# A change to a kernel

A Trainium2 kernel in Tile. Each change is traced through the code before it is run; then its result is given, and at the end why.

## The inputs

From the reference program:

~~~python
D_MODEL = 1024
BATCH = 1
SEQ = 1024
DEPTH = 2
EPS_RMS = 1e-6
EPS_LN = 1e-5
W_CONV = D_MODEL
CONV_K = 31
W_POOL = D_MODEL
POOL_WINDOWS = (2, 4, 8, 16)
POOL_GROUPS = len(POOL_WINDOWS)
POOL_GW = W_POOL // POOL_GROUPS
W_EVEN_IN = 3 * W_CONV + 2 * W_POOL
W_EVEN_MIX = W_CONV + W_POOL
LRU_HEADS = 12
LRU_HD = 128
W_LRU = LRU_HEADS * LRU_HD
LRU_CONV_K = 4
LRU_C = 8.0
N_EVEN = (DEPTH + 1) // 2
N_ODD = DEPTH // 2
kernel_name = "hybrid_conv_pool_rglru_trunk"
_drawn_inputs = setup_inputs
def setup_inputs(seed: int = 0) -> dict:
    key = jax.random.key(seed)
    ks = iter(jax.random.split(key, 32))
    f32 = jnp.float32
    def nrm(shape, scale):
        return jax.random.normal(next(ks), shape, f32) * scale
    x = jax.random.normal(next(ks), (BATCH, SEQ, D_MODEL), f32)
    a0 = jax.random.uniform(next(ks), (N_ODD, W_LRU), f32, 0.9, 0.999)
    s = a0 ** (1.0 / LRU_C)
    lru_lambda = jnp.log(s) - jnp.log1p(-s)
    return {
        "x": x,
        "norm_even": 1.0 + nrm((N_EVEN, D_MODEL), 0.02),
        "w_in_even": nrm((N_EVEN, D_MODEL, W_EVEN_IN), D_MODEL ** -0.5),
        "conv_a_w": nrm((N_EVEN, CONV_K, W_CONV), CONV_K ** -0.5),
        "conv_a_b": nrm((N_EVEN, W_CONV), 0.01),
        "ln_a_g": 1.0 + nrm((N_EVEN, W_CONV), 0.02),
        "ln_a_b": nrm((N_EVEN, W_CONV), 0.01),
        "pool_w": nrm((N_EVEN, POOL_GROUPS, POOL_GW, POOL_GW), POOL_GW ** -0.5),
        "pool_b": nrm((N_EVEN, POOL_GROUPS, POOL_GW), 0.01),
        "pool_scale": 1.0 + nrm((N_EVEN, W_POOL), 0.1),
        "w_out_even": nrm((N_EVEN, W_EVEN_MIX, D_MODEL), W_EVEN_MIX ** -0.5),
        "norm_odd": 1.0 + nrm((N_ODD, D_MODEL), 0.02),
        "w_in_odd": nrm((N_ODD, D_MODEL, 2 * W_LRU), D_MODEL ** -0.5),
        "conv_c_w": nrm((N_ODD, LRU_CONV_K, W_LRU), LRU_CONV_K ** -0.5),
        "conv_c_b": nrm((N_ODD, W_LRU), 0.01),
        "w_rg": nrm((N_ODD, LRU_HEADS, LRU_HD, LRU_HD), LRU_HD ** -0.5),
        "b_rg": nrm((N_ODD, W_LRU), 0.01),
        "w_ig": nrm((N_ODD, LRU_HEADS, LRU_HD, LRU_HD), LRU_HD ** -0.5),
        "b_ig": nrm((N_ODD, W_LRU), 0.01),
        "lru_lambda": lru_lambda,
        "w_out_odd": nrm((N_ODD, W_LRU, D_MODEL), W_LRU ** -0.5),
        "final_norm": 1.0 + nrm((D_MODEL,), 0.02),
    }
def setup_inputs(seed=0):
    import zlib
    import numpy as np
    out = dict(_drawn_inputs(seed))
    spreads = {}
    factors = {'norm_even': 4.422,
     'conv_a_b': 8.0,
     'ln_a_g': 8.0,
     'ln_a_b': 32.417,
     'pool_b': 8.0,
     'norm_odd': 6.427,
     'b_rg': 64.0,
     'b_ig': 51.345,
     'final_norm': 7.475,
     'conv_c_b': 8.0}
    for name, (base, spread) in spreads.items():
        noise = np.random.default_rng([zlib.crc32(name.encode()), seed]).standard_normal(out[name].shape)
        drawn = base * np.exp(spread * noise) if base else spread * noise
        out[name] = __import__('jax').numpy.asarray(drawn.astype(out[name].dtype))
    for name, factor in factors.items():
        out[name] = (out[name] * factor).astype(out[name].dtype)
    return out
~~~

## The kernel

This version passes the check below.

~~~python
from collections import deque
from contextlib import ExitStack
import concourse.bass as bass
import concourse.tile as tile
from concourse import mybir
from concourse.masks import make_identity
from concourse._compat import with_exitstack
F32 = mybir.dt.float32
F32R = mybir.dt.float32r
AF = mybir.ActivationFunctionType
ALU = mybir.AluOpType
P = 128
T = 1024
D = 1024
H = 512
NK = D // P
NT = T // P
NL = 12
CONV_K = 31
WINS = (2, 4, 8, 16)
EPS_RMS = 1e-6
EPS_LN = 1e-5
MM_US = 0.2155
TICK = 2
class Flow:
    def __init__(self, nc):
        self.nc = nc
        self.pe = 0.0
        self.dve = 0.0
        self.live = []
        self.done = set()
        self.back = deque()
        self.groups = 0
        self.busy = False
    def spawn(self, gen, delay=0):
        def body():
            for _ in range(delay):
                yield
            yield from gen
        g = body()
        self.live.append(g)
        return g
    def step(self, g):
        try:
            next(g)
        except StopIteration:
            self.live.remove(g)
            self.done.add(id(g))
    def need(self, g):
        while any(g is x for x in self.live):
            self.step(g)
    def fill(self, all_=False):
        while self.back and (all_ or self.dve < self.pe):
            self.back.popleft()()
    def tick(self):
        if self.busy:
            return
        self.busy = True
        for g in list(self.live):
            if any(g is x for x in self.live):
                self.step(g)
        self.fill()
        self.busy = False
    def mm(self, cols):
        self.pe += MM_US * cols / 512
    def group(self):
        if self.busy:
            return
        self.groups += 1
        if self.groups % TICK == 0:
            self.tick()
class Vec:
    def __init__(self, flow, eng):
        self.flow, self.eng = flow, eng
    def __getattr__(self, name):
        f = getattr(self.eng, name)
        def call(**kw):
            n = 1
            for s in kw["out"].shape[1:]:
                n *= s
            us = 0.07 + n / 960 * (0.62 if name in ("tensor_scalar", "tensor_copy") else 1.0)
            self.flow.dve = max(self.flow.dve, self.flow.pe - 2.0) + us
            return f(**kw)
        return call
@with_exitstack
def kernel_body(
    ctx: ExitStack,
    tc: tile.TileContext,
    x, norm_even, w_in_even, conv_a_w, conv_a_b, ln_a_g, ln_a_b, pool_w, pool_b, pool_scale,
    w_out_even, norm_odd, w_in_odd, conv_c_w, conv_c_b, w_rg, b_rg, w_ig, b_ig, lru_lambda,
    w_out_odd, final_norm, out,
):
    nc = tc.nc
    flow = Flow(nc)
    act, dve = nc.scalar, Vec(flow, nc.vector)
    spawn, need = flow.spawn, flow.need
    x, out = x[0], out[0]
    w_in_even, w_out_even, pool_w = w_in_even[0], w_out_even[0], pool_w[0]
    w_in_odd, w_out_odd = w_in_odd[0], w_out_odd[0]
    w_rg, w_ig = w_rg[0], w_ig[0]
    const = ctx.enter_context(tc.tile_pool(name="const", bufs=1))
    main = ctx.enter_context(tc.tile_pool(name="main", bufs=1))
    wpool = ctx.enter_context(tc.tile_pool(name="wpool", bufs=2))
    psum = ctx.enter_context(tc.tile_pool(name="psum", bufs=4, space=bass.MemoryType.PSUM))
    dram = ctx.enter_context(tc.tile_pool(name="dram", bufs=1, space=bass.MemoryType.DRAM))
    ctx.enter_context(tc.manual_schedule())
    def h_tile(name, dt=F32):
        return main.tile([P, T], dt, tag="h", bufs=16, name=name)
    def y_tile(name, dt=F32):
        return main.tile([P, T], dt, tag="y", bufs=16, name=name)
    def t_tile(name, dt=F32, shape=(P, T)):
        return main.tile(list(shape), dt, tag="t", bufs=9, name=name)
    def p_tile(name, dt=F32):
        return main.tile([P, T + 16], dt, tag="p", bufs=3, name=name)
    def new_ps(name):
        return psum.tile([P, T], F32, tag="ps", name=name)
    def f32(ap):
        return ap.bitcast(F32)
    def qs(q):
        return slice(q * H, (q + 1) * H)
    def blk(j):
        return slice(j * P, (j + 1) * P)
    def halves(hi, lo):
        return [(hi[:, qs(q)], lo[:, qs(q)]) for q in range(2)]
    def split(src, hi, lo):
        act.copy(out=hi, in_=src)
        yield
        dve.tensor_tensor(out=lo, in0=src, in1=f32(hi), op=ALU.subtract)
    def mm(ps, a, b, start, stop):
        nc.tensor.matmul(out=ps, lhsT=a, rhs=b, start=start, stop=stop)
        flow.mm(b.shape[-1])
    def mm3(ps, a, b, start, stop):
        mm(ps, a[0], b[0], start, False)
        mm(ps, a[1], b[0], False, False)
        mm(ps, a[0], b[1], False, stop)
        flow.group()
    def transpose(ps, src, idn):
        nc.tensor.transpose(out=ps, in_=src, identity=idn)
        flow.mm(256)
    stream = []
    def ask(name, src, a, b, where="w"):
        stream.append((name, src, a, b, where))
    def col_block(w, col):
        return w[:, col:col + P].rearrange("(k p) n -> p k n", p=P)
    def row_block(w, row, n, cols):
        return w[row:row + n * P, cols].rearrange("(k p) n -> p k n", p=P)
    PASSES = ((0, 1, 2), (3, 4, 5), (6, 7))
    def plan():
        order_a = []
        for g in range(4):
            i, j = 2 * g, 2 * g + 1
            order_a += [("glu", i), ("val", i), ("glu", j), ("val", j), ("bv", i), ("bv", j),
                        ("bg", i), ("pool", g), ("bg", j)]
        order_a += [("ag", i) for i in range(NK)]
        base = {"val": 0, "glu": D, "ag": 2 * D, "bv": 3 * D, "bg": 4 * D}
        for kind, i in order_a:
            if kind == "pool":
                ask(f"pw{i}", [pool_w[i].rearrange("(k p) e -> p k e", p=P)], 2, 256)
            else:
                ask(f"{kind}{i}", [col_block(w_in_even, base[kind] + i * P)], NK, P)
        for dts in PASSES:
            for k in range(0, 16, 2):
                row = k * P + D if k < 8 else (k - 8) * P
                ask(f"wo{dts[0]}_{k}", [row_block(w_out_even, row, 2, slice(dts[0] * P, (dts[-1] + 1) * P))],
                    2, len(dts) * P)
                if 2 <= k < 2 + 2 * len(dts):
                    d = dts[k // 2 - 1]
                    ask(f"xr{d}", [x[:, blk(d)].rearrange("(j p) n -> p j n", p=P)], NT, P, "h")
        order_c = [("X", 0), ("X", 1), ("X", 2), ("R", 0), ("G", 0), ("R", 1)]
        for i in range(3, NL):
            order_c += [("X", i), ("G", i - 2), ("R", i - 1)]
        order_c += [("G", NL - 2), ("R", NL - 1), ("G", NL - 1)]
        for kind, i in order_c:
            if kind == "R":
                if i % 2 == 0:
                    ask(f"rg{i}", [w[i:i + 2].rearrange("a p n -> p a n") for w in (w_rg, w_ig)], 4, P, "p")
            else:
                ask(f"{kind}{i}", [col_block(w_in_odd, i * P + (NL * P if kind == "G" else 0))], NK, P)
        for dh in range(2):
            for k in range(0, NL, 2):
                ask(f"wf{dh}_{k}", [row_block(w_out_odd, k * P, 2, qs(dh))], 2, H)
        return order_a, order_c
    order_a, order_c = plan()
    w_state = {"next": 0, "loaded": 0}
    w_raw, w_view, w_gen = {}, {}, {}
    def w_load(n):
        name, srcs, a, b, where = stream[n]
        raw = wpool.tile([P, T], F32, tag="w_raw", name=f"{name}_raw")
        v = raw[:, :a * b].rearrange("p (a b) -> p a b", a=a)
        m = a // len(srcs)
        for s, src in enumerate(srcs):
            nc.sync.dma_start(out=v[:, s * m:(s + 1) * m, :], in_=src)
        w_raw[n] = raw
    def w_split(n):
        name, srcs, a, b, where = stream[n]
        raw = w_raw.pop(n)
        if where == "w":
            hi = wpool.tile([P, T], F32R, tag="w_hi", name=f"{name}_hi")
            lo = wpool.tile([P, T], F32R, tag="w_lo", name=f"{name}_lo")
        elif where == "h":
            hi, lo = h_tile(f"{name}_hi", F32R), h_tile(f"{name}_lo", F32R)
        else:
            both = p_tile(f"{name}_hl", F32R)
            hi, lo = both[:, :a * b], both[:, a * b:2 * a * b]
        w_view[n] = [t[:, :a * b].rearrange("p (a b) -> p a b", a=a) for t in (hi, lo)]
        yield from split(raw[:, :a * b], hi[:, :a * b], lo[:, :a * b])
    def w_ahead(n):
        while w_state["loaded"] < min(n, len(stream)):
            w_load(w_state["loaded"])
            w_state["loaded"] += 1
    def w_get(name):
        n = w_state["next"]
        assert stream[n][0] == name, (stream[n][0], name)
        w_state["next"] += 1
        w_ahead(n + 1)
        if n not in w_gen:
            w_gen[n] = spawn(w_split(n))
        need(w_gen[n])
        w_ahead(n + 2)
        if n + 1 < len(stream):
            w_gen[n + 1] = spawn(w_split(n + 1))
            flow.step(w_gen[n + 1])
        w_ahead(n + 3)
        return w_view.pop(n)
    ident = const.tile([P, P], F32, name="ident")
    make_identity(nc, ident)
    ident_r = const.tile([P, P], F32R, name="ident_r")
    ones_r = const.tile([P, P], F32R, name="ones_r")
    ones = t_tile("ones", shape=(P, P))
    nc.vector.memset(ones, 1.0)
    dve.tensor_copy(out=ident_r, in_=ident)
    dve.tensor_copy(out=ones_r, in_=ones)
    inv_pos = const.tile([P, 16], F32, name="inv_pos")
    for j in range(16):
        nc.gpsimd.memset(inv_pos[:, j:j + 1], 1.0 / (j + 1))
    V_NE, V_CB, V_LG, V_LB, V_PB, V_PS, V_NO = range(7)
    vecs = [norm_even, conv_a_b, ln_a_g, ln_a_b, pool_b.rearrange("o g c -> o (g c)"), pool_scale, norm_odd]
    U_W, U_CB, U_BR, U_BI, U_LAM = 0, 4, 5, 6, 7
    NU = 8
    vec = const.tile([P, 7 * NK], F32, name="vec")
    cw = const.tile([P, CONV_K * NK], F32, name="cw")
    vec2 = const.tile([P, NU * NL], F32, name="vec2")
    psb = const.tile([P, NK], F32, name="psb")
    sp8 = const.tile([P, 2, NL], F32, name="sp8")
    def col(v, k):
        return vec[:, v * NK + k:v * NK + k + 1]
    def col2(u, i):
        return vec2[:, u * NL + i:u * NL + i + 1]
    def rstd_small(ms, n, eps, name):
        v = const.tile([P, n], F32, name=f"{name}_v")
        r = const.tile([P, n], F32, name=f"{name}_r")
        q = const.tile([P, n], F32, name=f"{name}_q")
        dve.tensor_scalar(out=v, in0=ms, scalar1=1.0 / D, scalar2=eps, op0=ALU.mult, op1=ALU.add)
        act.activation(out=q, in_=v, func=AF.Sqrt)
        dve.reciprocal(out=r, in_=q)
        dve.tensor_tensor(out=q, in0=r, in1=r, op=ALU.mult)
        dve.tensor_tensor(out=q, in0=q, in1=v, op=ALU.mult)
        dve.tensor_scalar(out=q, in0=q, scalar1=-0.5, scalar2=1.5, op0=ALU.mult, op1=ALU.add)
        dve.tensor_tensor(out=r, in0=r, in1=q, op=ALU.mult)
        return r
    hT = [halves(h_tile(f"h{k}H", F32R), h_tile(f"h{k}L", F32R)) for k in range(NK)]
    rows = y_tile("rows")[:, :H].rearrange("p (s c) -> p s c", s=4)
    xs = [t_tile(f"x{j}") for j in range(NT)]
    def load_x(j):
        nc.sync.dma_start(out=xs[j], in_=x[blk(j), :])
    def load_vec(i):
        nc.sync.dma_start(out=rows[i * NK:(i + 1) * NK, 0, :], in_=vecs[i][0].rearrange("(k p) -> k p", p=P))
    load_x(0)
    load_x(1)
    load_vec(0)
    load_x(2)
    load_x(3)
    w_ahead(1)
    load_x(4)
    load_x(5)
    for i in range(1, 7):
        load_vec(i)
    load_x(6)
    load_x(7)
    w_ahead(2)
    cwr = conv_a_w[0].rearrange("s (k p) -> (s k) p", p=P)
    nc.sync.dma_start(out=rows[:124, 1, :], in_=cwr[:124])
    nc.sync.dma_start(out=rows[:124, 2, :], in_=cwr[124:])
    nc.sync.dma_start(out=rows[:4 * NL, 3, :], in_=conv_c_w[0].rearrange("s (k p) -> (s k) p", p=P))
    for i, v in enumerate((conv_c_b, b_rg, b_ig, lru_lambda)):
        nc.sync.dma_start(out=rows[(4 + i) * NL:(5 + i) * NL, 3, :], in_=v[0].rearrange("(k p) -> k p", p=P))
    ss = const.tile([P, NT], F32, name="ss")
    def x_norm(q):
        for j in range(4 * q, 4 * q + 4):
            junk = y_tile(f"junk{j}")
            act.activation(out=junk, in_=xs[j], func=AF.Square, accum_out=ss[:, j:j + 1])
        rs = rstd_small(ss[:, 4 * q:4 * q + 4], 4, EPS_RMS, f"rsx{q}")
        for j in range(4):
            dve.tensor_scalar(out=xs[4 * q + j], in0=xs[4 * q + j], scalar1=rs[:, j:j + 1],
                              scalar2=None, op0=ALU.mult)
    def x_turn(q, k2):
        ps = new_ps(f"tx{q}{k2}")
        for k in (2 * k2, 2 * k2 + 1):
            pk = ps[:, qs(k % 2)]
            for j in range(4):
                transpose(pk[:, blk(j)], xs[4 * q + j][:, blk(k)], ident)
            hi, lo = hT[k][q]
            act.activation(out=hi, in_=pk, func=AF.Copy, scale=col(V_NE, k))
            dve.scalar_tensor_tensor(out=lo, in0=pk, scalar=col(V_NE, k), in1=f32(hi), op0=ALU.mult,
                                     op1=ALU.subtract)
    x_norm(0)
    pv = new_ps("pv")
    transpose(pv[:, :NK], rows[:NK, 0, :], ident[:NK, :NK])
    act.copy(out=vec[:, :NK], in_=pv[:, :NK])
    for k2 in range(4):
        x_turn(0, k2)
    wg0 = w_get("glu0")
    x_norm(1)
    def vecs_turn():
        pv = new_ps("pv2")
        transpose(pv[:, 0:7 * NK], rows[:7 * NK, 0, :], ident[:7 * NK, :7 * NK])
        transpose(pv[:, P:P + 124], rows[:124, 1, :], ident[:124, :124])
        transpose(pv[:, 2 * P:2 * P + 124], rows[:124, 2, :], ident[:124, :124])
        transpose(pv[:, 3 * P:3 * P + NU * NL], rows[:NU * NL, 3, :], ident[:NU * NL, :NU * NL])
        act.copy(out=vec[:, NK:], in_=pv[:, NK:7 * NK])
        act.copy(out=cw[:, :124], in_=pv[:, P:P + 124])
        act.copy(out=cw[:, 124:], in_=pv[:, 2 * P:2 * P + 124])
        act.copy(out=vec2, in_=pv[:, 3 * P:3 * P + NU * NL])
        dve.tensor_tensor(out=psb, in0=vec[:, V_PB * NK:(V_PB + 1) * NK],
                          in1=vec[:, V_PS * NK:(V_PS + 1) * NK], op=ALU.mult)
    def proj_half(ps, wh, wl, q):
        for k in range(NK):
            mm3(ps[:, qs(q)], (wh[:, k, :], wl[:, k, :]), hT[k][q], k == 0, k == NK - 1)
    def proj(name):
        wh, wl = w_get(name)
        ps = new_ps(f"{name}_ps")
        for q in range(2):
            proj_half(ps, wh, wl, q)
        return ps
    gate_d = dram.tile([NK, P, T], F32, name="gate_d")
    c = [None] * NK
    yb = [None] * NK
    us = [None] * NK
    sg_glu = [None] * NK
    dd = [None] * NK
    sbg = [None] * NK
    ssum = const.tile([P, T], F32, name="ssum") if False else None
    lnsum = []
    def conv_op(i, s):
        def emit():
            w = cw[:, (CONV_K - 1 - s) * NK + i:(CONV_K - 1 - s) * NK + i + 1]
            if s == 0:
                c[i] = y_tile(f"c{i}")
                dve.tensor_scalar(out=c[i], in0=us[i], scalar1=w, scalar2=col(V_CB, i),
                                  op0=ALU.mult, op1=ALU.add)
            else:
                dve.scalar_tensor_tensor(out=c[i][:, s:], in0=us[i][:, :T - s], scalar=w,
                                         in1=c[i][:, s:], op0=ALU.mult, op1=ALU.add)
        return emit
    def post_glu(i, ps):
        sg_glu[i] = t_tile(f"sg{i}")
        act.activation(out=sg_glu[i], in_=ps, func=AF.Sigmoid)
        yield
    def post_val(i, ps):
        us[i] = t_tile(f"u{i}")
        dve.tensor_tensor(out=us[i], in0=ps, in1=sg_glu[i], op=ALU.mult)
        mine = [conv_op(i, s) for s in range(CONV_K)]
        if i % 2 == 0:
            flow.back.extend(mine)
        else:
            other = [flow.back.pop() for _ in range(min(len(flow.back), CONV_K))][::-1]
            both = []
            for n in range(max(len(mine), len(other))):
                both += other[n:n + 1] + mine[n:n + 1]
            flow.back.extend(both)
        yield
    def post_bv(i, ps, w):
        vp = p_tile(f"vp{i}")
        nc.gpsimd.memset(vp[:, 0:16], 0.0)
        act.copy(out=vp[:, 16:], in_=ps)
        yield
        cur, sh = vp, 1
        while sh < w:
            nx = p_tile(f"dbl{i}_{sh}")
            lo = 16 if 2 * sh == w else 2 * sh - 1
            dve.tensor_tensor(out=nx[:, lo:], in0=cur[:, lo:], in1=cur[:, lo - sh:T + 16 - sh], op=ALU.add)
            cur, sh = nx, 2 * sh
        head = slice(16, 15 + w)
        dve.tensor_tensor(out=cur[:, head], in0=cur[:, head], in1=inv_pos[:, :w - 1], op=ALU.mult)
        dve.tensor_tensor(out=cur[:, head], in0=cur[:, head], in1=vp[:, head], op=ALU.subtract)
        dve.scalar_tensor_tensor(out=cur[:, 15 + w:], in0=cur[:, 15 + w:], scalar=1.0 / w,
                                 in1=vp[:, 15 + w:], op0=ALU.mult, op1=ALU.subtract)
        yield
        yield
        dh, dl = t_tile(f"dh{i}", F32R), t_tile(f"dl{i}", F32R)
        dd[i] = halves(dh, dl)
        yield from split(cur[:, 16:], dh, dl)
    def post_bg(i, ps):
        sbg[i] = t_tile(f"sbg{i}")
        act.activation(out=sbg[i], in_=ps, func=AF.Silu)
        if i % 2 == 1:
            yield
            dve.tensor_tensor(out=yb[i], in0=yb[i], in1=sbg[i], op=ALU.mult)
        yield
    def post_pool(i, ps):
        yb[i] = y_tile(f"yb{i}")
        act.activation(out=yb[i], in_=ps, func=AF.Identity, scale=col(V_PS, i), bias=psb[:, i:i + 1])
        if i % 2 == 0:
            yield
            dve.tensor_tensor(out=yb[i], in0=yb[i], in1=sbg[i], op=ALU.mult)
        yield
    def post_ag(i, ps):
        sg = t_tile(f"sag{i}")
        act.activation(out=sg, in_=ps, func=AF.Silu)
        yield
        nc.scalar.dma_start(out=gate_d[i], in_=sg)
    bv_gen = [None] * NK
    glu_gen = [None] * NK
    bg_gen = [None] * NK
    pool_gen = [None] * NK
    for kind, i in order_a:
        if kind == "glu" and i == 0:
            ps = new_ps("glu0_ps")
            proj_half(ps, *wg0, 0)
            for k2 in range(4):
                x_turn(1, k2)
            proj_half(ps, *wg0, 1)
            vecs_turn()
            glu_gen[0] = spawn(post_glu(0, ps))
        elif kind == "glu":
            glu_gen[i] = spawn(post_glu(i, proj(f"glu{i}")))
        elif kind == "val":
            ps = proj(f"val{i}")
            need(glu_gen[i])
            spawn(post_val(i, ps))
        elif kind == "bv":
            bv_gen[i] = spawn(post_bv(i, proj(f"bv{i}"), WINS[i // 2]))
        elif kind == "bg":
            ps = proj(f"bg{i}")
            if i % 2 == 1:
                need(pool_gen[i])
            bg_gen[i] = spawn(post_bg(i, ps))
        elif kind == "pool":
            idx = (2 * i, 2 * i + 1)
            pwh, pwl = w_get(f"pw{i}")
            for j in idx:
                need(bv_gen[j])
            for e, j in enumerate(idx):
                ps = new_ps(f"pool{j}")
                for q in range(2):
                    for k in range(2):
                        mm3(ps[:, qs(q)], (pwh[:, k, blk(e)], pwl[:, k, blk(e)]), dd[2 * i + k][q],
                            k == 0, k == 1)
                if e == 0:
                    need(bg_gen[j])
                pool_gen[j] = spawn(post_pool(j, ps))
        else:
            spawn(post_ag(i, proj(f"ag{i}")))
    for g in list(flow.live):
        if not any(g is w for w in w_gen.values()):
            need(g)
    flow.fill(all_=True)
    h1_d = dram.tile([T, D], F32, name="h1_d")
    def small_sum(ps, sh, sl):
        for j in range(NT):
            o = ps[:, 2 * j:2 * j + 2]
            mm(o, sh[:, blk(j)], ones_r[:, :2], True, False)
            mm(o, sl[:, blk(j)], ones_r[:, :2], False, True)
        return ps[:, :2 * NT].rearrange("p (j two) -> p j two", two=2)[:, :, 0]
    def over_part(ps, sh, sl):
        for q in range(2):
            mm(ps[:, qs(q)], ones_r, sh[:, qs(q)], True, False)
            mm(ps[:, qs(q)], ones_r, sl[:, qs(q)], False, True)
    def spread_rstd(total, eps, name, alloc, dst):
        sh, sl = alloc(f"{name}_sh", F32R), alloc(f"{name}_sl", F32R)
        yield from split(total, sh, sl)
        yield
        yield
        ps = new_ps(f"{name}_sum")
        ms = small_sum(ps, sh, sl)
        yield
        r = rstd_small(ms, NT, eps, name)
        dg = alloc(f"{name}_dg")
        dve.tensor_tensor(out=dg.rearrange("p (j t) -> p j t", j=NT),
                          in0=ident.unsqueeze(1).to_broadcast([P, NT, P]),
                          in1=r.unsqueeze(2).to_broadcast([P, NT, P]), op=ALU.mult)
        yield
        yield
        dh, dl = alloc(f"{name}_dh", F32R), alloc(f"{name}_dl", F32R)
        yield from split(dg, dh, dl)
        yield
        yield
        ps = new_ps(f"{name}_bc")
        over_part(ps, dh, dl)
        yield
        act.copy(out=dst, in_=ps)
        yield
    ya_ready = [False] * NK
    def layer_norm():
        ssum = h_tile("lnsum")
        for i in range(1, NK):
            dve.tensor_tensor(out=ssum, in0=c[0] if i == 1 else ssum, in1=c[i], op=ALU.add)
            yield
        sh, sl = h_tile("ln_sh", F32R), h_tile("ln_sl", F32R)
        yield from split(ssum, sh, sl)
        yield
        yield
        ps = new_ps("mean")
        over_part(ps, sh, sl)
        yield
        mu = h_tile("mu")
        act.activation(out=mu, in_=ps, func=AF.Copy, scale=1.0 / D)
        yield
        yield
        qsum = h_tile("lnq")
        sq = None
        for i in range(NK):
            dve.tensor_tensor(out=c[i], in0=c[i], in1=mu, op=ALU.subtract)
            if i >= 2:
                dve.tensor_tensor(out=qsum, in0=qsum, in1=sq, op=ALU.add)
            sq = qsum if i == 0 else h_tile(f"lnsq{i}")
            act.activation(out=sq, in_=c[i], func=AF.Square)
            yield
        dve.tensor_tensor(out=qsum, in0=qsum, in1=sq, op=ALU.add)
        yield
        rstd = h_tile("ln_rstd")
        yield from spread_rstd(qsum, EPS_LN, "ln", h_tile, rstd)
        yield
        sg, ag = [None] * NK, [None] * NK
        for i in range(NK + 2):
            if i < NK:
                ag[i] = h_tile(f"agr{i}")
                nc.sync.dma_start(out=ag[i], in_=gate_d[i])
                dve.tensor_tensor(out=c[i], in0=c[i], in1=rstd, op=ALU.mult)
            if 1 <= i <= NK:
                sg[i - 1] = h_tile(f"lns{i - 1}")
                act.activation(out=sg[i - 1], in_=c[i - 1], func=AF.Silu, scale=col(V_LG, i - 1),
                               bias=col(V_LB, i - 1))
            if i >= 2:
                dve.tensor_tensor(out=c[i - 2], in0=sg[i - 2], in1=ag[i - 2], op=ALU.mult)
                ya_ready[i - 2] = True
            yield
    ln = spawn(layer_norm())
    ys = yb + c
    hT2 = [None] * NK
    qs1 = [None]
    def post_h1(d, ps):
        raw = t_tile(f"h1_{d}")
        g = col(V_NO, d)
        hT2[d] = halves(h_tile(f"k{d}H", F32R), h_tile(f"k{d}L", F32R))
        for q in range(2):
            act.copy(out=raw[:, qs(q)], in_=ps[:, qs(q)])
            act.activation(out=hT2[d][q][0], in_=raw[:, qs(q)], func=AF.Copy, scale=g)
            dve.scalar_tensor_tensor(out=hT2[d][q][1], in0=raw[:, qs(q)], scalar=g,
                                     in1=f32(hT2[d][q][0]), op0=ALU.mult, op1=ALU.subtract)
        if d == 0:
            qs1[0] = t_tile("h1q")
            act.activation(out=qs1[0], in_=raw, func=AF.Square)
            sq = None
        else:
            sq = t_tile(f"h1sq{d}")
            act.activation(out=sq, in_=raw, func=AF.Square)
        yield
        if d > 0:
            dve.tensor_tensor(out=qs1[0], in0=qs1[0], in1=sq, op=ALU.add)
        yield
        yield
        tp = new_ps(f"h1t{d}")
        for j in range(NT):
            transpose(tp[:, blk(j)], raw[:, blk(j)], ident)
        yield
        yield
        hn = t_tile(f"h1n{d}")
        act.copy(out=hn, in_=tp)
        yield
        nc.scalar.dma_start(out=h1_d[:, blk(d)].rearrange("(j p) n -> p j n", p=P),
                            in_=hn.rearrange("p (j n) -> p j n", j=NT))
    def y_split(p, k):
        hi, lo = t_tile(f"yh{p}_{k}", F32R), t_tile(f"yl{p}_{k}", F32R)
        sv[p, k] = halves(hi, lo)
        yield from split(ys[k], hi, lo)
    sv, sgen = {}, {}
    seq = [(p, k) for p in range(3) for k in range(16)]
    def want(n):
        if n >= len(seq) or n in sgen:
            return
        p, k = seq[n]
        if k >= 8:
            while not ya_ready[k - 8]:
                flow.step(ln)
        sgen[n] = spawn(y_split(p, k))
    h1_gen = [None] * NK
    want(0)
    for p, dts in enumerate(PASSES):
        pss = {d: new_ps(f"o{d}") for d in dts}
        wv = {}
        def go(k, d):
            s = blk(d - dts[0])
            for q in range(2):
                mm3(pss[d][:, qs(q)], (wv[k][0][:, s], wv[k][1][:, s]), sv[p, k][q], k == 0, k == 15)
        for k in range(16):
            n = 16 * p + k
            want(n)
            need(sgen[n])
            if k % 2 == 0:
                hi, lo = w_get(f"wo{dts[0]}_{k}")
                wv[k], wv[k + 1] = [(hi[:, kk, :], lo[:, kk, :]) for kk in range(2)]
            if k == 14:
                continue
            if k < 15:
                for j, d in enumerate(dts):
                    go(k, d)
                    if j == 0 and k != 7:
                        want(n + 1)
                if k == 7:
                    want(n + 1)
                if k % 2 == 0 and 2 <= k < 2 + 2 * len(dts):
                    d = dts[k // 2 - 1]
                    xh, xl = w_get(f"xr{d}")
                    for j in range(NT):
                        mm(pss[d][:, blk(j)], xh[:, j, :], ident_r, False, False)
                        mm(pss[d][:, blk(j)], xl[:, j, :], ident_r, False, False)
            else:
                for d in dts:
                    go(14, d)
                    if d == dts[0]:
                        want(n + 1)
                    go(15, d)
                    h1_gen[d] = spawn(post_h1(d, pss[d]))
    bc = [None]
    def norm_odd_gen():
        need(h1_gen[NK - 1])
        bc[0] = t_tile("rstd1")
        yield from spread_rstd(qs1[0], EPS_RMS, "h1", t_tile, bc[0])
    def softplus8():
        lam = vec2[:, U_LAM * NL:(U_LAM + 1) * NL]
        la, e, s, s2, pl = [const.tile([P, NL], F32, name=f"sp_{n}") for n in range(5)]
        act.activation(out=la, in_=lam, func=AF.Abs)
        act.activation(out=e, in_=la, func=AF.Exp, scale=-1.0)
        yield
        dve.tensor_scalar(out=s, in0=e, scalar1=2.0, scalar2=None, op0=ALU.add)
        dve.reciprocal(out=s, in_=s)
        dve.tensor_tensor(out=s, in0=s, in1=e, op=ALU.mult)
        dve.tensor_tensor(out=s2, in0=s, in1=s, op=ALU.mult)
        dve.tensor_scalar(out=pl, in0=s2, scalar1=1.0 / 17, scalar2=1.0 / 15, op0=ALU.mult, op1=ALU.add)
        for n in (13, 11, 9, 7, 5, 3, 1):
            dve.tensor_tensor(out=pl, in0=pl, in1=s2, op=ALU.mult)
            dve.tensor_scalar(out=pl, in0=pl, scalar1=1.0 / n, scalar2=None, op0=ALU.add)
        dve.tensor_tensor(out=pl, in0=pl, in1=s, op=ALU.mult)
        dve.tensor_scalar(out=la, in0=lam, scalar1=-1.0, scalar2=0.0, op0=ALU.mult, op1=ALU.max)
        dve.tensor_scalar(out=la, in0=la, scalar1=8.0, scalar2=None, op0=ALU.mult)
        dve.tensor_scalar(out=pl, in0=pl, scalar1=16.0, scalar2=None, op0=ALU.mult)
        dve.tensor_tensor(out=sp8[:, 0, :], in0=pl, in1=la, op=ALU.add)
        dve.tensor_scalar(out=sp8[:, 1, :], in0=sp8[:, 0, :], scalar1=-1.0, scalar2=None, op0=ALU.mult)
        yield
    hs = [None] * NL
    xc = [None] * NL
    xcs = [None] * NL
    rgw = [None] * NL
    def post_x(i, ps):
        xr = p_tile(f"xr{i}")
        nc.gpsimd.memset(xr[:, 0:4], 0.0)
        dve.tensor_tensor(out=xr[:, 4:T + 4], in0=ps, in1=bc[0], op=ALU.mult)
        yield
        xc[i] = t_tile(f"xc{i}")
        act.activation(out=xc[i], in_=xr[:, 4:T + 4], func=AF.Identity, scale=col2(U_W + 3, i),
                       bias=col2(U_CB, i))
        yield
        for s in range(1, 4):
            dve.scalar_tensor_tensor(out=xc[i], in0=xr[:, 4 - s:T + 4 - s], scalar=col2(U_W + 3 - s, i),
                                     in1=xc[i], op0=ALU.mult, op1=ALU.add)
        yield
        yield
        xh, xl = t_tile(f"xch{i}", F32R), t_tile(f"xcl{i}", F32R)
        xcs[i] = halves(xh, xl)
        yield from split(xc[i], xh, xl)
    def post_r(i, pss):
        gates = []
        for h in range(2):
            gt = y_tile(f"ri{i}{h}")
            act.activation(out=gt, in_=pss[h], func=AF.Sigmoid, bias=col2(U_BR + h, i))
            gates.append(gt)
        r, ig = gates
        yield
        dve.tensor_tensor(out=xc[i], in0=ig, in1=xc[i], op=ALU.mult)
        a, m = ig, t_tile(f"m{i}")
        act.activation(out=a, in_=r, func=AF.Exp, scale=sp8[:, 1, i:i + 1])
        act.activation(out=r, in_=r, func=AF.Tanh, scale=sp8[:, 0, i:i + 1])
        act.activation(out=m, in_=a, func=AF.Square)
        yield
        yield
        dve.scalar_tensor_tensor(out=m, in0=m, scalar=1.0, in1=r, op0=ALU.add, op1=ALU.mult)
        yield
        act.activation(out=m, in_=m, func=AF.Sqrt)
        yield
        dve.tensor_tensor(out=m, in0=m, in1=xc[i], op=ALU.mult)
        hs[i] = y_tile(f"hs{i}")
        dve.tensor_tensor_scan(out=hs[i], data0=a, data1=m, initial=0.0, op0=ALU.mult, op1=ALU.add)
        yield
    def post_g(i, ps):
        gt = t_tile(f"gt{i}")
        dve.tensor_tensor(out=gt, in0=ps, in1=bc[0], op=ALU.mult)
        yield
        act.activation(out=gt, in_=gt, func=AF.Silu)
        yield
        need(r_gen[i])
        dve.tensor_tensor(out=hs[i], in0=hs[i], in1=gt, op=ALU.mult)
        yield
    x_gen, r_gen, g_gen = [None] * NL, [None] * NL, [None] * NL
    nrm = spawn(norm_odd_gen())
    soft = spawn(softplus8(), 20)
    hT = hT2
    pend = []
    for kind, i in order_c:
        if kind == "X":
            if i == 0:
                wh, wl = w_get("X0")
                ps = new_ps("X0_ps")
                for k in range(NK):
                    if k == NK - 1:
                        while hT2[k] is None:
                            flow.tick()
                    for q in range(2):
                        mm3(ps[:, qs(q)], (wh[:, k, :], wl[:, k, :]), hT[k][q], k == 0, k == NK - 1)
                pend.append((0, ps))
            elif i < 3:
                pend.append((i, proj(f"X{i}")))
            else:
                x_gen[i] = spawn(post_x(i, proj(f"X{i}")))
            if i == 1:
                need(nrm)
                for n, ps in pend:
                    x_gen[n] = spawn(post_x(n, ps))
            if i == 2:
                x_gen[2] = spawn(post_x(*pend[-1]))
        elif kind == "R":
            if i == 0:
                need(soft)
            if i % 2 == 0:
                hi, lo = w_get(f"rg{i}")
                for a in range(2):
                    rgw[i + a] = [(hi[:, 2 * h + a, :], lo[:, 2 * h + a, :]) for h in range(2)]
            need(x_gen[i])
            rps = []
            for h in range(2):
                ps = new_ps(f"ri{i}{h}_ps")
                for q in range(2):
                    mm3(ps[:, qs(q)], rgw[i][h], xcs[i][q], True, True)
                rps.append(ps)
            r_gen[i] = spawn(post_r(i, rps))
        else:
            g_gen[i] = spawn(post_g(i, proj(f"G{i}")))
    fn = p_tile("fn")[:, :T]
    nc.sync.dma_start(out=fn, in_=final_norm.rearrange("(o d) -> o d", o=1).to_broadcast([P, D]))
    ss2 = const.tile([P, 2, NT], F32, name="ss2")
    h2 = [None] * 4
    fv, fgen = {}, {}
    def f_split(dh, k):
        need(g_gen[k])
        mk = t_tile if dh == 0 and k < 2 else h_tile
        hi, lo = mk(f"fh{dh}{k}", F32R), mk(f"fl{dh}{k}", F32R)
        fv[dh, k] = halves(hi, lo)
        yield from split(hs[k], hi, lo)
    def f_want(dh, k):
        if k >= NL:
            dh, k = dh + 1, 0
        if dh < 2 and (dh, k) not in fgen:
            fgen[dh, k] = spawn(f_split(dh, k))
    def post_half0(pr, ps, h1n):
        h2[pr] = y_tile(f"h2_{pr}")
        dve.tensor_tensor(out=h2[pr], in0=ps, in1=h1n.rearrange("p j n -> p (j n)"), op=ALU.add)
        yield
        for jj in range(2):
            junk = t_tile(f"junkf{pr}{jj}", shape=(P, H))
            act.activation(out=junk, in_=h2[pr][:, qs(jj)], func=AF.Square,
                           accum_out=ss2[:, 0, 2 * pr + jj:2 * pr + jj + 1])
        yield
    def post_half1(j, ps, h1n):
        hb = t_tile(f"hb{j}", shape=(P, H))
        dve.tensor_tensor(out=hb, in0=ps, in1=h1n, op=ALU.add)
        junk = t_tile(f"junkg{j}", shape=(P, H))
        act.activation(out=junk, in_=hb, func=AF.Square, accum_out=ss2[:, 1, j:j + 1])
        ms = const.tile([P, 1], F32, name=f"fms{j}")
        dve.tensor_tensor(out=ms, in0=ss2[:, 0, j:j + 1], in1=ss2[:, 1, j:j + 1], op=ALU.add)
        rs = rstd_small(ms, 1, EPS_RMS, f"fin{j}")
        o = t_tile(f"o{j}")
        ha = h2[j // 2][:, qs(j % 2)]
        dve.scalar_tensor_tensor(out=o[:, :H], in0=ha, scalar=rs, in1=fn[:, :H], op0=ALU.mult, op1=ALU.mult)
        dve.scalar_tensor_tensor(out=o[:, H:], in0=hb, scalar=rs, in1=fn[:, H:], op0=ALU.mult, op1=ALU.mult)
        nc.sync.dma_start(out=out[blk(j), :], in_=o)
        yield
    f_want(0, 0)
    for dh in range(2):
        tail = 2 if dh == 0 else 4
        pss = [new_ps(f"f{dh}{pr}") for pr in range(4)]
        wv = {}
        def go(k, j):
            yh, yl = fv[dh, k][j // 4]
            s = blk(j % 4)
            mm3(pss[j // 2][:, qs(j % 2)], (yh[:, s], yl[:, s]), wv[k], k == 0, k == NL - 1)
        for k in range(NL):
            f_want(dh, k)
            need(fgen[dh, k])
            if k % 2 == 0:
                hi, lo = w_get(f"wf{dh}_{k}")
                wv[k], wv[k + 1] = [(hi[:, kk, :], lo[:, kk, :]) for kk in range(2)]
            if k < NL - tail:
                for j in range(NT):
                    go(k, j)
                    if j == 1:
                        f_want(dh, k + 1)
        f_want(dh, NL)
        for pr in range(4):
            js = (2 * pr, 2 * pr + 1)
            if dh == 0:
                h1n = t_tile(f"h1n{dh}{pr}", shape=(P, 2, H))
                nc.sync.dma_start(out=h1n, in_=row_block(h1_d, 2 * pr * P, 2, qs(dh)))
                for j in js:
                    for k in range(NL - tail, NL):
                        go(k, j)
                spawn(post_half0(pr, pss[pr], h1n))
            else:
                for j in js:
                    h1n = t_tile(f"h1n{dh}{j}", shape=(P, H))
                    nc.sync.dma_start(out=h1n, in_=h1_d[blk(j), qs(dh)])
                    for k in range(NL - tail, NL):
                        go(k, j)
                    spawn(post_half1(j, pss[pr][:, qs(j % 2)], h1n))
    for g in list(flow.live):
        need(g)
_INS = ['x', 'norm_even', 'w_in_even', 'conv_a_w', 'conv_a_b', 'ln_a_g', 'ln_a_b', 'pool_w', 'pool_b',
        'pool_scale', 'w_out_even', 'norm_odd', 'w_in_odd', 'conv_c_w', 'conv_c_b', 'w_rg', 'b_rg',
        'w_ig', 'b_ig', 'lru_lambda', 'w_out_odd', 'final_norm']
_OUTS = [((1, 1024, 1024), 'float32')]
def kernel(**inputs):
    import numpy as _np
    import concourse.bacc as _bacc
    import concourse.tile as _tile
    from concourse import mybir as _mybir
    from concourse.bass_utils import run_bass_kernel_spmd as _run
    nc = _bacc.Bacc("TRN2", target_bir_lowering=False, num_devices=1)
    arrays, args = {}, []
    for name in _INS:
        a = _np.ascontiguousarray(inputs[name])
        arrays[f"in_{name}_dram"] = a
        args.append(nc.dram_tensor(f"in_{name}_dram", a.shape, _mybir.dt.from_np(a.dtype), kind="ExternalInput").ap())
    for i, (shape, dtype) in enumerate(_OUTS):
        dt = _mybir.dt.from_np(_np.dtype(dtype))
        args.append(nc.dram_tensor(f"out_{i}_dram", shape, dt, kind="ExternalOutput").ap())
    with _tile.TileContext(nc) as tc:
        kernel_body(tc, *args)
    r = _run(nc, [arrays], core_ids=[0])
    got = tuple(r.results[0][f"out_{i}_dram"] for i in range(len(_OUTS)))
    return got[0]
~~~

## The check

Each version is built for the chip and then run in the instruction-level simulator with its race detector on. The run must end, and the outputs must be finite and agree with the reference within bounds. A version can fail by a data race, a semaphore race, a deadlock, NaN or inf, wrong values, a read of memory that it has not written, or a refusal by the build. The simulator fills memory that was never written with NaN and refuses most reads of bytes that still belong to an earlier tile. Tile gives a tile its slot at its first write; tiles of one tag take their slots in the order in which the code first writes them, while other ready work may be reordered; a deadlock over slots is found when the kernel is built.

## Change 1, to the kernel above

~~~diff
--- before.py
+++ after.py
@@ -149,8 +149,8 @@
         order_a = []
         for g in range(4):
             i, j = 2 * g, 2 * g + 1
-            order_a += [("glu", i), ("val", i), ("glu", j), ("val", j), ("bv", i), ("bv", j),
-                        ("bg", i), ("pool", g), ("bg", j)]
+            order_a += [("glu", i), ("val", i), ("bv", i), ("bv", j), ("glu", j), ("val", j),
+                        ("pool", g), ("bg", i), ("bg", j)]
         order_a += [("ag", i) for i in range(NK)]
         base = {"val": 0, "glu": D, "ag": 2 * D, "bv": 3 * D, "bg": 4 * D}
         for kind, i in order_a:
@@ -253,8 +253,11 @@
         dve.tensor_scalar(out=v, in0=ms, scalar1=1.0 / D, scalar2=eps, op0=ALU.mult, op1=ALU.add)
         act.activation(out=q, in_=v, func=AF.Sqrt)
         dve.reciprocal(out=r, in_=q)
-        dve.tensor_tensor(out=q, in0=r, in1=r, op=ALU.mult)
-        dve.tensor_tensor(out=q, in0=q, in1=v, op=ALU.mult)
+        if n == 1:
+            dve.scalar_tensor_tensor(out=q, in0=v, scalar=r, in1=r, op0=ALU.mult, op1=ALU.mult)
+        else:
+            dve.tensor_tensor(out=q, in0=r, in1=r, op=ALU.mult)
+            dve.tensor_tensor(out=q, in0=q, in1=v, op=ALU.mult)
         dve.tensor_scalar(out=q, in0=q, scalar1=-0.5, scalar2=1.5, op0=ALU.mult, op1=ALU.add)
         dve.tensor_tensor(out=r, in0=r, in1=q, op=ALU.mult)
         return r
@@ -271,13 +274,11 @@
     load_x(2)
     load_x(3)
     w_ahead(1)
-    load_x(4)
-    load_x(5)
+    for j in range(4, NT):
+        load_x(j)
+    w_ahead(2)
     for i in range(1, 7):
         load_vec(i)
-    load_x(6)
-    load_x(7)
-    w_ahead(2)
     cwr = conv_a_w[0].rearrange("s (k p) -> (s k) p", p=P)
     nc.sync.dma_start(out=rows[:124, 1, :], in_=cwr[:124])
     nc.sync.dma_start(out=rows[:124, 2, :], in_=cwr[124:])
@@ -285,32 +286,34 @@
     for i, v in enumerate((conv_c_b, b_rg, b_ig, lru_lambda)):
         nc.sync.dma_start(out=rows[(4 + i) * NL:(5 + i) * NL, 3, :], in_=v[0].rearrange("(k p) -> k p", p=P))
     ss = const.tile([P, NT], F32, name="ss")
-    def x_norm(q):
-        for j in range(4 * q, 4 * q + 4):
-            junk = y_tile(f"junk{j}")
-            act.activation(out=junk, in_=xs[j], func=AF.Square, accum_out=ss[:, j:j + 1])
-        rs = rstd_small(ss[:, 4 * q:4 * q + 4], 4, EPS_RMS, f"rsx{q}")
+    def x_norm(j):
+        junk = y_tile(f"junk{j}")
+        act.activation(out=junk, in_=xs[j], func=AF.Square, accum_out=ss[:, j:j + 1])
+        rs = rstd_small(ss[:, j:j + 1], 1, EPS_RMS, f"rsx{j}")
+        dve.tensor_scalar(out=xs[j], in0=xs[j], scalar1=rs, scalar2=None, op0=ALU.mult)
+    def x_turn(q, ks, mid=None):
+        pss = [new_ps(f"tx{q}{k}") for k in ks[::2]]
+        pks = {k: pss[n // 2][:, qs(n % 2)] for n, k in enumerate(ks)}
         for j in range(4):
-            dve.tensor_scalar(out=xs[4 * q + j], in0=xs[4 * q + j], scalar1=rs[:, j:j + 1],
-                              scalar2=None, op0=ALU.mult)
-    def x_turn(q, k2):
-        ps = new_ps(f"tx{q}{k2}")
-        for k in (2 * k2, 2 * k2 + 1):
-            pk = ps[:, qs(k % 2)]
-            for j in range(4):
-                transpose(pk[:, blk(j)], xs[4 * q + j][:, blk(k)], ident)
+            if mid is not None:
+                mid(j)
+            for k in ks:
+                transpose(pks[k][:, blk(j)], xs[4 * q + j][:, blk(k)], ident)
+        for k in ks:
             hi, lo = hT[k][q]
-            act.activation(out=hi, in_=pk, func=AF.Copy, scale=col(V_NE, k))
-            dve.scalar_tensor_tensor(out=lo, in0=pk, scalar=col(V_NE, k), in1=f32(hi), op0=ALU.mult,
+            act.activation(out=hi, in_=pks[k], func=AF.Copy, scale=col(V_NE, k))
+            dve.scalar_tensor_tensor(out=lo, in0=pks[k], scalar=col(V_NE, k), in1=f32(hi), op0=ALU.mult,
                                      op1=ALU.subtract)
-    x_norm(0)
+    act.activation(out=ss[:, 0:1], in_=ident[:, 0:1], func=AF.Sqrt)
+    for j in range(4):
+        x_norm(j)
     pv = new_ps("pv")
     transpose(pv[:, :NK], rows[:NK, 0, :], ident[:NK, :NK])
     act.copy(out=vec[:, :NK], in_=pv[:, :NK])
-    for k2 in range(4):
-        x_turn(0, k2)
+    x_turn(0, range(NK))
     wg0 = w_get("glu0")
-    x_norm(1)
+    for j in range(4, NT):
+        x_norm(j)
     def vecs_turn():
         pv = new_ps("pv2")
         transpose(pv[:, 0:7 * NK], rows[:7 * NK, 0, :], ident[:7 * NK, :7 * NK])
@@ -339,8 +342,6 @@
     sg_glu = [None] * NK
     dd = [None] * NK
     sbg = [None] * NK
-    ssum = const.tile([P, T], F32, name="ssum") if False else None
-    lnsum = []
     def conv_op(i, s):
         def emit():
             w = cw[:, (CONV_K - 1 - s) * NK + i:(CONV_K - 1 - s) * NK + i + 1]
@@ -352,7 +353,11 @@
                 dve.scalar_tensor_tensor(out=c[i][:, s:], in0=us[i][:, :T - s], scalar=w,
                                          in1=c[i][:, s:], op0=ALU.mult, op1=ALU.add)
         return emit
+    def conv_until(left):
+        while len(flow.back) > left:
+            flow.back.popleft()()
     def post_glu(i, ps):
+        conv_until(CONV_K if i % 2 else 2 * CONV_K)
         sg_glu[i] = t_tile(f"sg{i}")
         act.activation(out=sg_glu[i], in_=ps, func=AF.Sigmoid)
         yield
@@ -393,16 +398,12 @@
     def post_bg(i, ps):
         sbg[i] = t_tile(f"sbg{i}")
         act.activation(out=sbg[i], in_=ps, func=AF.Silu)
-        if i % 2 == 1:
-            yield
-            dve.tensor_tensor(out=yb[i], in0=yb[i], in1=sbg[i], op=ALU.mult)
+        yield
+        dve.tensor_tensor(out=yb[i], in0=yb[i], in1=sbg[i], op=ALU.mult)
         yield
     def post_pool(i, ps):
         yb[i] = y_tile(f"yb{i}")
         act.activation(out=yb[i], in_=ps, func=AF.Identity, scale=col(V_PS, i), bias=psb[:, i:i + 1])
-        if i % 2 == 0:
-            yield
-            dve.tensor_tensor(out=yb[i], in0=yb[i], in1=sbg[i], op=ALU.mult)
         yield
     def post_ag(i, ps):
         sg = t_tile(f"sag{i}")
@@ -417,23 +418,26 @@
         if kind == "glu" and i == 0:
             ps = new_ps("glu0_ps")
             proj_half(ps, *wg0, 0)
-            for k2 in range(4):
-                x_turn(1, k2)
+            x_turn(1, range(4))
+            wv0 = w_get("val0")
+            psv = new_ps("val0_ps")
+            proj_half(psv, *wv0, 0)
+            x_turn(1, range(4, NK))
             proj_half(ps, *wg0, 1)
             vecs_turn()
             glu_gen[0] = spawn(post_glu(0, ps))
+            proj_half(psv, *wv0, 1)
         elif kind == "glu":
             glu_gen[i] = spawn(post_glu(i, proj(f"glu{i}")))
         elif kind == "val":
-            ps = proj(f"val{i}")
+            ps = proj(f"val{i}") if i else psv
             need(glu_gen[i])
             spawn(post_val(i, ps))
         elif kind == "bv":
             bv_gen[i] = spawn(post_bv(i, proj(f"bv{i}"), WINS[i // 2]))
         elif kind == "bg":
             ps = proj(f"bg{i}")
-            if i % 2 == 1:
-                need(pool_gen[i])
+            need(pool_gen[i])
             bg_gen[i] = spawn(post_bg(i, ps))
         elif kind == "pool":
             idx = (2 * i, 2 * i + 1)
@@ -446,8 +450,6 @@
                     for k in range(2):
                         mm3(ps[:, qs(q)], (pwh[:, k, blk(e)], pwl[:, k, blk(e)]), dd[2 * i + k][q],
                             k == 0, k == 1)
-                if e == 0:
-                    need(bg_gen[j])
                 pool_gen[j] = spawn(post_pool(j, ps))
         else:
             spawn(post_ag(i, proj(f"ag{i}")))
~~~

### Trace

1. Hunks in order.
 - `order_a`: bv, bv, glu j, val j, pool, bg i, bg j. Touches the weight stream and tags t, p, ps.
 - `rstd_small`: for n == 1, one `scalar_tensor_tensor` with `r` as both scalar and in1.
 - Loads: all x rows, then `w_ahead(2)`, then vectors.
 - `x_norm` per row tile; `x_turn(q, ks)` with several PSUM tiles; a Sqrt into `ss[:, 0:1]`.
 - Two unused names are removed; `conv_until` is added and called in `post_glu`.
 - `post_bg` always multiplies into `yb`; `post_pool` never does.
 - glu0: `w_get("val0")` and half of val0 move inside glu0; `need` lines move.

2. Stream order. `plan` asks from the same `order_a`: glu0, val0, bv0, bv1, glu1, val1, pw0, bg0, bg1. The calls are `w_get` glu0, then val0 inside the glu0 branch. The val branch uses `psv` when i is 0, so the next call is bv0. The assert in `w_get` holds for every group.

3. `rstd_small`. q = (v·r)·r, the same product with a different association. `r` is [P, 1] fp32 in SBUF, both as per-partition scalar and as tensor input; both tensors and the scalar start at partition 0. Values stay right.

4. Space. Large pools: w 6 × 4096 = 24576, h 65536, y 65536, t 36864, p 3 × 4160 = 12480, together 204992 bytes. Const, with small tiles rounded to 32 bytes: base tiles 3360, rsx 24 × 32 = 768, ln and h1 192, sp_ 320, ss2 64, fms 256, fin 768, together 5728. The total is 210720, below the 212992 bytes (208 KiB) the Trainium skill gives as roughly usable. The growth is 576 bytes.

5. Norm and turn. The Sqrt reads `ident`, already written, and writes `ss[:, 0:1]`; the Square of row 0 overwrites it through a tracked dependency. `x_turn(0, range(8))` first writes four ps tiles after pv. Each is two banks, so with `bufs=4` the fourth needs pv's slot; `act.copy(out=vec[:, :NK], in_=pv[:, :NK])` precedes it. Each `pks[k]` is one 2 KiB bank holding four transposes and no accumulation, so bit clearing does no harm. The scale `col(V_NE, k)` lies in the first eight columns, copied already.

6. PSUM in glu0. Live tiles are glu0_ps, two tx tiles, val0_ps, then two more tx tiles after the first pair is evacuated. At most four are needed. The halves of glu0_ps and val0_ps lie in separate banks, so their groups do not clear each other.

7. The w_hi and w_lo slots at this point. Both tags have two slots. `w_get("glu0")` fills slot one and steps the split of val0, which fills slot two. Now `w_get("val0")`, n = 1, runs `need(w_gen[1])`, then `w_gen[n + 1] = spawn(w_split(n + 1))` and `flow.step(w_gen[n + 1])`. That step issues `act.copy(out=hi, in_=src)` into bv0_hi, a third tile. Is glu0_hi free? Its last readers are in `proj_half(ps, *wg0, 1)`, issued later.

8. Following the wait. The bv0_hi copy on ScalarE waits until TensorE finishes `proj_half(ps, *wg0, 1)`. Those matmuls at k = 4..7 read `hT[k][1]`, written by `act.activation(out=hi, in_=pks[k], ...)` in `x_turn(1, range(4, NK))`. That activation comes after the bv0_hi copy in ScalarE's code order. The Trainium skill calls the ScalarE queue strict FIFO. If emission keeps code order, the copy waits for matmuls that wait for an activation behind it: a cycle. The bv0_lo subtract, issued by a tick inside `proj_half(psv, *wv0, 0)`, stands likewise before the DVE writes of `lo`.

9. Could reordering open the cycle? Ready work may be placed ahead of a write that lacks a slot, and the activations of x_turn need nothing from bv0. That would free it. Against this stands `ctx.enter_context(tc.manual_schedule())`: the body interleaves all work by hand. The old code kept this invariant: at each `w_get(n)` every read of tile n-1 had been issued. `tail = 2 if dh == 0 else 4` fits it too: two weight tiles are held across the tail only where no further weight follows. The change is the first place that writes a third weight tile while the first still has unissued reads. What manual_schedule does is not in the printed lines, so certainty is limited.

10. t slots in the new order. After glu0: u0, then dh/dl for bv0 and bv1 (five), sg1 and u1 (seven), at most nine. For group 1, `conv_until(62)` leaves u0, u1; u2 and four dd tiles make seven, with sbg tiles freed by the multiply. `conv_until(31)` at glu3 then retires u0 and u1 before sg3. The last group is the same. At odd i, `flow.back` holds at most 31 operations, all of channel i-1, so the pop in `post_val` keeps order.

11. bg and pool. `yb[i]` is written by `post_pool`; `need(pool_gen[i])` precedes `post_bg`, so the multiply reads a written tile and `sbg[i]` is its own. The pool matmuls need `bv_gen[j]` for both j, which remains. y holds eight c and eight yb, sixteen in all, once rows and the junk tiles are done.

12. p slots. bv0 runs about five steps against eight ticks during bv1's projection, so vp, cur and nx of one chain clear before the next needs three. This closes.

13. Weighing. Arithmetic, PSUM, the t, p and y tags, the stream order and space hold. The exposed place is the bv0_hi write in `w_get("val0")`: in code order it waits on glu0's second half, which needs ScalarE work behind it. With manual scheduling the likely outcome is a slot deadlock found at the build; a scheduler that moves the x_turn activations ahead would let it pass.

Verdict before the run: it deadlocks (chance of passing: 39 in 100).

### Result

The version deadlocked.

~~~text
DeadlockException: Deadlock detected!
Tile glu1_raw_490 (needed by I-491, InstDMACopy from kernel.py::192) is waiting for a slot of tag 'w_raw' of pool 'wpool' (bufs=2); all of that tag's slots are held by bv0_raw_267, bv1_raw_373.
Tile bv0_hi_370 (needed by I-372, InstTensorCopy from kernel.py::126) is waiting for a slot of tag 'w_hi' of pool 'wpool' (bufs=2); all of that tag's slots are held by glu0_hi_260, val0_hi_264.
If the tiles on a line above must be live at the same time, raise bufs= for their tag or give some of them another tag.
  line 847, in kernel: with _tile.TileContext(nc) as tc:
~~~

## Trying a fix

Steps 7 and 8 found it: `bv0_hi_370` wants a third slot of `w_hi` (bufs=2) while `glu0_hi_260` and `val0_hi_264` hold both. `glu1_raw_490` waits because the split of `bv0_raw_267` is stuck. The split must start after `proj_half(ps, *wg0, 1)`.

~~~diff
--- before.py
+++ after.py
@@ -209,5 +209,10 @@
             w_load(w_state["loaded"])
             w_state["loaded"] += 1
-    def w_get(name):
+    def w_next():
+        n = w_state["next"]
+        if n < len(stream):
+            w_gen[n] = spawn(w_split(n))
+            flow.step(w_gen[n])
+    def w_get(name, ahead=True):
         n = w_state["next"]
         assert stream[n][0] == name, (stream[n][0], name)
@@ -218,7 +223,6 @@
         need(w_gen[n])
         w_ahead(n + 2)
-        if n + 1 < len(stream):
-            w_gen[n + 1] = spawn(w_split(n + 1))
-            flow.step(w_gen[n + 1])
+        if ahead:
+            w_next()
         w_ahead(n + 3)
         return w_view.pop(n)
@@ -420,5 +424,5 @@
             proj_half(ps, *wg0, 0)
             x_turn(1, range(4))
-            wv0 = w_get("val0")
+            wv0 = w_get("val0", ahead=False)
             psv = new_ps("val0_ps")
             proj_half(psv, *wv0, 0)
@@ -427,4 +431,5 @@
             vecs_turn()
             glu_gen[0] = spawn(post_glu(0, ps))
+            w_next()
             proj_half(psv, *wv0, 1)
         elif kind == "glu":
~~~

The bv0 split now starts once every read of glu0_hi and glu0_lo is issued, so its two writes wait only on earlier work. bv1_raw still loads early, into the slot of val0_raw, whose split is complete. No tile or byte is added. The remaining risk is a second slot shortage in t or p under the new `order_a`, which the first deadlock hid; the counts give at most nine and three. Chance of passing: 82 in 100.

The patched version passed the check.

The run confirms that starting the bv0 split after `proj_half(ps, *wg0, 1)` removes the deadlock, and that no second slot shortage follows. It did not test the change's other hunks one by one, and the patched version was not run on a chip. The patch cures the fault. Up to the end of `proj_half(ps, *wg0, 1)` it gives up no overlap that two slots allow, since the first write of bv0_hi needs the slot of glu0_hi, which is read until then. The try's sentence that the split must start after `proj_half(ps, *wg0, 1)` is stricter than this cycle requires: a start between `x_turn(1, range(4, NK))` and that call would already put the activations and subtracts that those reads need ahead of the two writes. That placement was not run. Leaving that start to `w_get("bv0")` would also respect the slots.

## Why change 1 failed

The deciding rule builds on the check's description: a tile gets its slot at its first write, so where `tc.manual_schedule()` fixes each engine's order, that write must not wait on reads that need work behind it in its own engine's order. Before the change, `w_get("val0")` came after both glu0 halves, so the prefetch found every read of the glu0 tiles already issued.

On a chip. The build stops while the instructions are being ordered, so no program exists and nothing reaches a chip.

The trace in hindsight. Steps 7 and 8 decided it. Step 9 is false in "at each `w_get(n)` every read of tile n-1 had been issued": at `w_get("xr0")` the k = 3 half of wo0_2 is unread, and at `w_get("G0")` the R1 part of rg0 is. Neither blocked, since xr0 lies in tag h and rg0 in tag p. Step 9 is also false in saying that `tail` fits this invariant: at `w_get("wf1_10")` no read of wf1_8 has been issued, which did not block because no weight follows wf1_10. The sums recount: 204992, 5728, 210720 and 576 bytes. Step 9's open doubt, resting on the unprinted behaviour of `manual_schedule`, is settled for this case: no reordering at the build broke the wait. The glu1_raw wait went unforeseen. The patched version passed, so the slot counts of steps 10 to 12 hid no second fault.

To carry over. When a prefetching weight fetch is moved earlier in a hand-ordered kernel, list the unissued reads of every tile that holds the slots its prefetch writes, and check whether those reads need, directly or through another engine, work that stands behind the prefetch's write.
